# A change to a kernel

A Trainium2 kernel in raw Bass. Each change is traced through the code before it is run; then its result is given, and at the end why.

## The inputs

From the reference program:

~~~python
D_MODEL = 1024
BATCH = 1
SEQ = 256
DEPTH = 1
GRID_W = 64
CTX_LEN = 256
NORM_EPS = 1e-6
ROPE_BASE = 10000.0
MASK_VALUE = -1e30
DA_HEADS = 4
DA_HEAD_DIM = 64
Q_BLOCK = 128
WA_HEADS = 8
WA_KV_HEADS = 2
WA_GROUP = WA_HEADS // WA_KV_HEADS
WA_HEAD_DIM = 64
WINDOW = 128
BAND_BLOCK = WINDOW
QA_COLS = DA_HEADS * 2 * DA_HEAD_DIM
KA_COLS = DA_HEADS * 2 * DA_HEAD_DIM
VA_COLS = DA_HEADS * 2 * DA_HEAD_DIM
QB_COLS = WA_HEADS * WA_HEAD_DIM
KB_COLS = WA_KV_HEADS * WA_HEAD_DIM
VB_COLS = WA_KV_HEADS * WA_HEAD_DIM
IN_COLS = QA_COLS + KA_COLS + VA_COLS + QB_COLS + KB_COLS + VB_COLS
SPLIT_POINTS = [QA_COLS, QA_COLS + KA_COLS, QA_COLS + KA_COLS + VA_COLS,
                QA_COLS + KA_COLS + VA_COLS + QB_COLS,
                QA_COLS + KA_COLS + VA_COLS + QB_COLS + KB_COLS]
DA_OUT = DA_HEADS * 2 * DA_HEAD_DIM
WA_OUT = WA_HEADS * WA_HEAD_DIM
MIX_WIDTH = DA_OUT + WA_OUT
N_EXPERTS = 32
TOP_K = 4
D_EXPERT = 1024
SWIGLU_LIMIT = 7.0
MOBA_HEADS = 8
def setup_inputs(seed=0):
    out = dict(first_inputs(seed))
    for name, value in second_inputs(seed + 1).items():
        if name != "x":
            out[name + "_2"] = value
    return out
def setup_inputs(seed=0):
    import zlib
    import numpy as np
    out = dict(_drawn_inputs(seed))
    spreads = {}
    factors = {'norm1_g': 2.961,
     'lam_k1': 8.0,
     'lam_q2': 8.0,
     'sink': 64.0,
     'b_router': 3.815,
     'b_gate_up': 8.0,
     'b_down': 22.104,
     'norm_mem_2': 3.091,
     'ffn_conv_b_2': 3.446,
     'subln_g': 3.0,
     'swa_sinks_2': 4.478}
    for name, (base, spread) in spreads.items():
        noise = np.random.default_rng([zlib.crc32(name.encode()), seed]).standard_normal(out[name].shape)
        drawn = base * np.exp(spread * noise) if base else spread * noise
        out[name] = __import__('jax').numpy.asarray(drawn.astype(out[name].dtype))
    for name, factor in factors.items():
        out[name] = (out[name] * factor).astype(out[name].dtype)
    return out
~~~

## The kernel

This version passes the check below. Parts that the changes do not touch are left out, as marked.

~~~python
from contextlib import ExitStack
import numpy as np
import concourse.bass as bass
from concourse import mybir
F32 = mybir.dt.float32
F32R = mybir.dt.float32r
I32 = mybir.dt.int32
U32 = mybir.dt.uint32
ALU = mybir.AluOpType
ACT = mybir.ActivationFunctionType
AX = mybir.AxisListType
P = 128
D = 1024
KC = D // P
T = 256
TT = T // P
# ... lines 17 to 20 left out
MEM_SCALE = P ** -0.5
# ... lines 22 to 34 left out
SLOT = 4096
# ... lines 36 to 39 left out
PART = 1024
HI_PARTS = SLOT // PART
# ... lines 42 to 55 left out
AT_X = 0
# ... lines 57 to 69 left out
AT_H, AT_QMB, AT_KMB = 2048, 6144, 7168
# ... lines 71 to 77 left out
AT_POSTROW, AT_LASTROW = 17152, 19200
# ... lines 79 to 105 left out
def build(nc, io, out):
    ctx = ExitStack()
    with ctx:
# ... lines 109 to 118 left out
        w_high = sb("w_high", [P, HI_PARTS, KC, P], F32R)
# ... lines 120 to 136 left out
        sums_mix, roots_mix = sb("sums_mix", [P, 2, TT]), sb("roots_mix", [P, 2, TT])
        eps_mix = sb("eps_mix", [P, TT])
        sums_post, sums_ffn, sums_last = sb("sums_post", [P, TT]), sb("sums_ffn", [P, TT]), sb("sums_last", [P, TT])
        roots_post, roots_ffn, roots_last = sb("roots_post", [P, TT]), sb("roots_ffn", [P, TT]), sb("roots_last", [P, TT])
# ... lines 141 to 163 left out
        ps = ctx.enter_context(nc.psum_tensor("ps", [P, 8, 512], F32))
# ... lines 165 to 208 left out
        x_tm, diag = buf(AT_X, TT, D), buf(AT_DIAG, TT, P)
        g2_diag, g2_rows = buf(AT_G2D, KC, P), buf(AT_G2, 512)
        final_row, post_row, last_row = buf(AT_GROW, D), buf(AT_POSTROW, D), buf(AT_LASTROW, D)
        unread_tm = {"mix": buf(AT_S2, D), "post": buf(AT_QMB, D), "last": buf(AT_H, D)}
        step_tm = {"post": buf(AT_GME, TT, D), "last": buf(AT_UB, TT, D)}
# ... lines 214 to 259 left out
        g2_set, g2_mm, rows_in, x2_mm, z_set = (sem("g2_set"), sem("g2_mm"), sem("rows_in"), sem("x2_mm"),
                                                sem("z_set"))
        sum_set, diag_set, turn_mm, mo_mm = sem("sum_set"), sem("diag_set"), sem("turn_mm"), sem("mo_mm")
# ... lines 263 to 326 left out
        def split_after(n):
            free = [p for p in range(HI_PARTS, N_PARTS1) if LAST_JOB[p - HI_PARTS] == n]
# ... lines 329 to 332 left out
        def step_a(a):
            return (a // 4, a % 4) if a < N_DA else ((a - N_DA) % 2, (a - N_DA) // 2)
        def p_upto(a):
            return a + 1 if a < N_DA else N_DA + 2 * (a - N_DA + 1)
        TURNS = []
        for a in range(N_AT + 2):
            if 1 <= a <= N_AT:
                TURNS.append(("p", a - 1, 0))
                if a - 1 >= N_DA:
                    TURNS.append(("p", a - 1, 1))
        TURNS += [("y", 0, 0), ("y", 1, 0)]
        def turn(kind, a, c=0):
            return TURNS.index((kind, a, c))
        ADA_STEP = len(JOBS) - EARLY + 1
        ADA_STEPS = (4, 5, 7, 8, 10, 11, 13, 15)
        N_CHUNKS = 8
        CHUNKS_FROM = N_EXPERTS // 2 - 1 - N_CHUNKS
        def chunk(n):
            return ("k", n // 2, n % 2) if n < 4 else ("v", n // 2, n % 2)
        def memory_weights(i):
            return buf(AT_KVW[i], KC, 256)
        def ada_at(a):
            return 4 + ADA_STEPS.index(a) if a in ADA_STEPS else None
        C_JOBS = ([("qmb", 0), ("qmb", 1), ("kmb", 0), ("kmb", 1), ("vmb", 0), ("vmb", 1), ("qme", 0), ("qme", 1),
                   ("qsw", 0), ("qsw", 1), ("kvsw", 0)] + [("gate", i) for i in range(12)])
        C_EARLY, N_C = 6, 24
        BIAS_STEP = 13
        BR_STEP = 22
        def c_filler(a):
            return C_EARLY + a if a < 13 else (C_EARLY + a - 5 if 18 <= a < 22 else None)
        C_UNIT = {"qmb": 0, "kmb": 1, "vmb": 2, "qme": 3, "qsw": 4, "kvsw": 5}
        PARTS = []
        for name, i in C_JOBS:
            u = V_IN + (C_UNIT[name] if name != "gate" else 6 + i // 2)
            PARTS += [(u, 2 * P if name == "kvsw" else 512, 2 * (i % 2) + c) for c in range(2)]
        J_OUT = len(PARTS) // 2
        PARTS += [(V_OUT + k // 4, None, k % 4) for k in range(KC)]
        J_UP = len(PARTS) // 2
        PARTS += [(V_UP + n, 512, m) for n in range(FC // 2) for m in range(4)]
        J_DN = len(PARTS) // 2
        PARTS += [(V_DN + f // 4, None, f % 4) for f in range(FC)]
        N_JOBS = len(PARTS) // 2
        def part_of(n, of):
            c, width, i = PARTS[n]
            v = of[:, SLOT_C[c % RING2], :]
            if width is None:
                return v[:, PART * i:PART * i + PART].rearrange("p (k n) -> p k n", k=KC)
            return v[:, 0:KC * width].rearrange("p (k n) -> p k n", k=KC)[:, :, P * i:P * i + P]
        def part_hi(n):
            return w_high[:, n % HI_PARTS]
        def row_of(part, half):
            return part[:, 4 * half:4 * half + 4].rearrange("p k n -> p (k n)")
        def bank_c(j):
            return 4 + j if j < 2 else j % 2
# ... lines 387 to 392 stand in the diff
            kind, j, qt = (0, 2, 1)[a // 8], a % 8 // 2, a % 2
            return kind, j, qt, (T if kind == 2 else P * (qt + 1)), (1 if kind == 2 else 2)
        NORM1, NORM_CTX, NORM_MEM, NORM2, NORM_MIX, NORM_POST, NORM_FFN, NORM_LAST = range(8)
        def chain(engine, done):
            count = [0]
            def link(ins):
                count[0] += 1
                ins.then_inc(done, 1)
                engine.wait_ge(done, count[0])
            return link
        block = ctx.enter_context(nc.Block())
        freed = [(ada_mm, n + 1) for n in range(4)]
        freed += [(proj_mm, 1 + max(LAST_JOB[p] for p in range(N_PARTS1) if PARTS1[p][0] == U_IN + u)) for u in range(5)]
        freed += [(ada_mm, n + 1) for n in range(4, 12)] + [(out_mm, 2), (out_mm, 4)]
        freed_c = [(br_mm, 4 * (c - V_BR) + 4) if V_BR <= c < V_OUT
                   else (part_mm, 1 + max(n for n, part in enumerate(PARTS) if part[0] == c))
                   for c in range(len(second))]
        @block.sync
        def _(sp):
            def load(u, dst, src):
                at = SLOT_1[u]
                if at >= RING1:
                    sp.wait_ge(proj_mm, JOBS.index(("vb", 0)) + 1)
                elif at in SLOT_1[:u]:
                    sp.wait_ge(*freed[max(v for v in range(u) if SLOT_1[v] == at)])
                sp.dma_start(dst, src).then_inc(slot_full[at], 16)
            def pair_of(q, src, full):
                at = PAIRS[q]
                sp.dma_start(ring[:, at:at + 2, :].rearrange("p a n -> p (a n)"), src).then_inc(full[at], 16)
            def load_memory(i):
                sp.dma_start(memory_weights(i).rearrange("p k n -> p (k n)"), memory[i]).then_inc(kvw_in["kkvv"[i]], 16)
            def stream():
                def step(e, third):
                    sp.wait_ge(moe_units, e * UNITS_EXPERT - 2)
                    pair_of(0, w_gu[e, 1], slot_full)
                    sp.wait_ge(moe_units, e * UNITS_EXPERT - 1)
                    pair_of(1, w_dn[e - 1], slot_full)
                    sp.wait_ge(moe_units, e * UNITS_EXPERT)
                    pair_of(2, third, slot_full)
                def in_quarters(n, src):
                    q = n % 3
                    whole = ring[:, PAIRS[q]:PAIRS[q] + 2, :].rearrange("p a n -> p (a n)")
                    for i in range(4):
                        if i < 3:
                            sp.wait_ge(early_used, 3 * n + i + 1)
                        else:
                            sp.wait_ge(moe_units, n + 1)
                        at = slice(SLOT // 2 * i, SLOT // 2 * i + SLOT // 2)
                        sp.dma_start(whole[:, at], src[:, at]).then_inc(
                            quarter_in[q, i] if i < 3 else slot_full[PAIRS[q]], 16)
                for n, src in enumerate((w_gu[1, 1], w_dn[0], w_gu[2, 0])):
                    in_quarters(n, src)
                with sp.Fori(2, N_EXPERTS - 1) as e:
                    step(e, w_gu[e + 1, 0])
# ... lines 447 to 456 left out
            for u, src in enumerate(first):
                if u == U_IN:
                    at = SLOT_1[u]
                    sp.wait_ge(*freed[max(v for v in range(u) if SLOT_1[v] == at)])
                    for i in range(HI_PARTS):
                        of_part = slice(PART * i, PART * i + PART)
                        sp.dma_start(ring[:, at, of_part], src[:, of_part]).then_inc(
                            first_part_in[i] if i < HI_PARTS - 1 else slot_full[at], 16)
# ... lines 465 to 488 left out
            sp.dma_start(final_row, io["rows"][:, 0, :]).then_inc(rows_in, 16)
# ... lines 490 to 504 left out
            for t in range(TT):
                for half in range(2):
                    sp.wait_ge(o_set, 2 * t + half + 1)
                    at = slice(512 * half, 512 * half + 512)
                    sp.dma_start(out[:, t, at], x_tm[:, t, at]).then_inc(o_out, 16)
# ... lines 510 to 540 left out
        def _(pe):
# ... lines 542 to 547 left out
            def keep_warm(bank, count):
                for _ in range(count):
                    mm(ps[:, bank, 0:T], ident, cos, True, True)
# ... lines 551 to 582 left out
            def project(n):
# ... lines 584 to 598 left out
                if name == "va":
# ... lines 600 to 602 left out
                    w_hi = w_high[:, p % HI_PARTS:p % HI_PARTS + 2].rearrange("p c k n -> p k c n")
# ... lines 604 to 862 left out
            def round_pe():
# ... lines 864 to 894 left out
                    if pair is not None:
                        pe.wait_ge(s_ready, pair + 1)
                        gather(0, 2 * SLOTS)
                    pe.wait_ge(sgt_ready, e + 1)
                    if not last:
                        filled_pair(1, e + 1)
                    if 1 in early:
                        filled_early(1)
                    down(1, 0, last)
                    if pair is not None:
                        gathered(pair, False)
                        gather(1, 2 * SLOTS)
                    if n is not None:
                        memory_chunk(n)
                    down(1, 1, last)
                    if pair is not None:
                        gathered(pair, True)
                    if n is not None:
                        pe.wait_ge(kv_act, n + 1)
                pe.wait_ge(s_ready, 1)
                gather(0, 2 * SLOTS)
                gather(1, 2 * SLOTS, 3)
                add_biases(0)
                add_biases(1)
                pe.wait_ge(bgu_in, 16)
                biases(0)
                gathered(0, True)
                filled_pair(0, 1)
                gate_up(0, 0, 0, True)
                filled_pair(1, 1)
                gate_up(0, 1, 1, True)
                body(1, 1, 1, early=(0, 1))
                body(2, 0, None, early=(2,))
                with pe.Fori(1, CHUNKS_FROM) as i:
                    body(i * 2 + 1, 1, i + 1)
                    body(i * 2 + 2, 0, None)
                for n in range(N_CHUNKS):
                    i = CHUNKS_FROM + n
                    body(i * 2 + 1, 1, i + 1)
                    body(i * 2 + 2, 0, None, n)
                body(N_EXPERTS - 1, 1, None, last=True)
                turn_hidden(N_EXPERTS - 1)
                combined(N_EXPERTS - 2)
                turn_gates(N_EXPERTS - 1)
                pe.wait_ge(at_ready, N_EXPERTS)
                pe.wait_ge(sgt_ready, N_EXPERTS + 1)
                down(2, 0, True)
                down(2, 1, True)
                combined(N_EXPERTS - 1, x2_mm)
            pe.wait_ge(most_set, 1)
            count = pe.value_load(most_i[0:1, 0:1], min_val=0, max_val=T)
            round_pe()
            with pe.If(count > SLOTS):
                with pe.Fori(1, ROUNDS_MORE + 1) as r:
# ... lines 949 to 955 stand in the diff
                    pe.wait_ge(h_lo_set, 2 * KC + k - 3)
                for t in range(TT):
                    last = turned(x_tm, t, k)
                last.then_inc(turn_mm, 1)
            def columns(n, o, hi, lo):
                w_hi, w_lo = part_hi(n), part_of(n, ring_r)
                pe.wait_ge(w_lo_set, N_PARTS1 + n + 1)
                for k in range(KC):
                    if n == 0:
                        pe.wait_ge(h_lo_set, 2 * KC + k + 1)
                    if n == 2 * J_UP:
                        pe.wait_ge(h_lo_set, 3 * KC + k + 1)
                    last = split_product(o, w_hi[:, k, :], w_lo[:, k, :], hi[:, k, :], lo[:, k, :], k == 0, k == KC - 1)
                last.then_inc(part_mm, 1)
            def rows_of(n, o, hi, lo):
                w_hi, w_lo = part_hi(n), part_of(n, ring_r)
                pe.wait_ge(w_lo_set, N_PARTS1 + n + 1)
                for t in range(TT):
                    tok = slice(P * t, P * t + P)
                    for k in range(KC):
                        last = split_product(o[:, t], hi[:, k, tok], lo[:, k, tok], w_hi[:, k, :], w_lo[:, k, :], k == 0,
                                             k == KC - 1)
                last.then_inc(part_mm, 1)
            def project_c(j):
                name, i = C_JOBS[j]
                if j >= 2:
                    pe.wait_ge(c_act, j - 1)
                if name == "vmb":
                    pe.wait_ge(w_lo_set, N_PARTS1 + 2 * j + 2)
                    b = 2 * j % HI_PARTS
                    w_hi = w_high[:, b:b + 2].rearrange("p c k n -> p k c n")
                    w_lo = ring_r[:, SLOT_C[PARTS[2 * j][0] % RING2], :].rearrange("p (k n) -> p k n", k=KC)[:, :, T * i:T * i + T]
                    for t in range(TT):
                        tok = slice(P * t, P * t + P)
                        for k in range(KC):
                            last = split_product(ps[:, bank_c(j), T * t:T * t + T], x_hi[:, k, tok], h_lo[:, k, tok], w_hi[:, k],
                                                 w_lo[:, k], k == 0, k == KC - 1)
                    last.then_inc(part_mm, 2)
                    return
                for c in range(2):
                    n = 2 * j + c
                    if name == "kvsw" and c:
                        rows_of(n, ps[:, bank_c(j), T:2 * T].rearrange("p (t n) -> p t n", t=TT), x_hi, h_lo)
                    else:
                        columns(n, ps[:, bank_c(j), T * c:T * c + T], x_hi, h_lo)
            for n in range(C_EARLY):
                project_c(n)
            def scores_c(a):
                kind, j, qt, keys, heads = step_c(a)
                b = a % 2
                if a % 8 == 0:
                    pe.wait_ge(c_act, (C_EARLY, C_EARLY + 2, C_EARLY + 5)[a // 8])
                if a >= 2:
                    pe.wait_ge(c_exp, sum(step_c(s)[4] for s in range(a - 1)))
# ... lines 1010 to 1095 left out
            keep_warm(3, 15)
            pe.wait_ge(br_used, 12)
            for t in range(TT):
                pe.wait_ge(diag_set, TT + t + 1)
                for k in range(KC):
                    if t and k >= 4:
                        pe.wait_ge(h_lo_set, 3 * KC + k - 3)
                    last = turned(x_tm, t, k)
# ... lines 1104 to 1127 left out
        def _(act):
            A = nc.scalar.activation
            tables = [0]
            def load_table(func):
                at = tables[0]
                tables[0] += 1
                A(unread[:, at:at + 1], eps[0:1, 0:1], func)
            act.dma_start(small[:, 0:SMALL_FIRST], io["small"][:, 0:SMALL_FIRST]).then_inc(small_in, 16)
            act.dma_start(buckets[0:33], io["buckets"]).then_inc(bucket_in, 16)
            def square(norm, k, dst, src, scale=1.0):
                if k >= 2:
                    act.wait_ge(sq_used, KC * norm + k - 1)
                A(dst, src, ACT.Square, scale=scale).then_inc(sq_set, 1)
            act.wait_ge(ones_set, 3)
            load_table(ACT.Sigmoid)
            act.wait_ge(small_in, 16)
            A(csig[:], col("cvec"), ACT.Sigmoid).then_inc(csig_set, 1)
            load_table(ACT.Sqrt)
# ... lines 1146 to 1149 left out
            A(rope1[:, 0:T], ps[:, 7, 0:T], ACT.Sqrt, bias=eps[:, 0:1], scale=1.0 / D).then_inc(root_set, 1)
# ... lines 1151 to 1160 left out
            def split_hi1(p):
                u, _, m = PARTS1[p]
                if u == U_IN and m < HI_PARTS - 1:
# ... lines 1164 to 1166 left out
                if p >= HI_PARTS:
                    act.wait_ge(proj_mm, LAST_JOB[p - HI_PARTS] + 1)
# ... lines 1169 to 1182 left out
            for p in range(2, HI_PARTS):
# ... lines 1184 to 1193 left out
            A(nrm[:, 1], ps[:, 7, 0:T], ACT.Sqrt, bias=eps[:, 0:1], scale=1.0 / D).then_inc(root_set, 1)
# ... lines 1195 to 1225 left out
            for n in range(4, EARLY):
# ... lines 1227 to 1231 left out
                if n == MEM_JOB + 4:
                    act.wait_ge(mem_mm, 1)
                    A(nrm[:, 1], ps[:, 7, 0:T], ACT.Sqrt, bias=eps[:, 0:1], scale=1.0 / D).then_inc(root_set, 1)
            act.wait_ge(lam_set, 1)
            A(lamv[:, 2:4], lamv[:, 0:2], ACT.Exp).then_inc(lame_set, 1)
            act.wait_ge(subln_set, 1)
            act.wait_ge(bias_out, 16)
            def copy_turn(kind, s, c=0):
                act.wait_ge(pt_mm, turn(kind, s, c) + 1)
                src = ps[:, 2, :].rearrange("p (a b) -> p a b", a=4)
                if kind == "y":
                    A(yT[:, 0:4, P * s:P * s + P], src, ACT.Copy, scale=subln_s[:, 0:1]).then_inc(pt_set, 1)
# ... lines 1244 to 1252 left out
            for a in range(N_AT + 2):
                if a < N_AT:
# ... lines 1255 to 1258 left out
                    for c in range(2):
                        A(e_a[:, b, c], ps[:, 4 + 2 * b + c, :], ACT.Exp, bias=negm[:, b, c:c + 1], scale=QK_SCALE,
                          accum_out=esum[:, b, c:c + 1]).then_inc(exp_set, 1)
                    if a >= N_DA:
                        for c in range(2):
                            A(esink[:, b, c:c + 1], col("sink")[:, 2 * j + c:2 * j + c + 1], ACT.Exp,
# ... lines 1265 to 1269 left out
                if a == N_AT:
                    load_table(ACT.Sqrt)
# ... lines 1272 to 1300 left out
            A(roots_2[:], ps[:, 3, 64:66], ACT.Sqrt, bias=eps[:, 0:1], scale=1.0 / D).then_inc(root_set, 1)
            load_table(ACT.Exp)
            act.wait_ge(top_set, 1)
            for t in range(TT):
                A(top_e[:, t], top_v[:, t, 0:TOP_K], ACT.Exp, bias=top_n[:, t:t + 1],
                  accum_out=top_s[:, t:t + 1]).then_inc(tope_set, 1)
# ... lines 1307 to 1312 left out
            load_table(ACT.Sigmoid)
            def copy_gather(half, n, width, bank=2):
                act.wait_ge(gather_mm, n)
                for c in range(4):
                    k = 4 * half + c
                    last = A(xg[:, k, 0:width], ps[:, bank, P * c:P * c + width], ACT.Identity,
                             bias=modcol[:, 24 + k, 0:1], scale=scale2[:, k:k + 1])
                last.then_inc(x_ready, 1)
            def sigmoid(e):
                act.wait_ge(g_ready, e + 1)
                A(sig_e, g_e, ACT.Sigmoid, scale=SWIGLU_ALPHA).then_inc(sig_ready, 1)
# ... lines 1324 to 1337 left out
            def round_act():
                A(y_e, small[:, SMALL_AT["cos"][0]:SMALL_AT["cos"][0] + 512], ACT.Copy, scale=0.0).then_inc(y_ready, 1)
                A(sgt, cos, ACT.Copy, scale=0.0).then_inc(sgt_ready, 1)
# ... lines 1341 to 1356 left out
                    body(i * 2 + 2, None)
                for n in range(N_CHUNKS):
                    i = CHUNKS_FROM + n
                    body(i * 2 + 1, i + 1)
                    body(i * 2 + 2, None, n)
                body(N_EXPERTS - 1, None)
                copy_hidden(N_EXPERTS - 1)
                copy_gates(N_EXPERTS - 1)
            round_act()
            act.wait_ge(most_set, 1)
            with act.If(act.value_load(most_i[0:1, 0:1], min_val=0, max_val=T) > SLOTS):
                with act.Fori(1, ROUNDS_MORE + 1) as r:
                    more_act(r)
                act.wait_ge(more_done, ROUNDS_MORE * N_EXPERTS)
            load_table(ACT.Sqrt)
            def split_hi_part(n):
                act.wait_ge(slot_full[SLOT_C[PARTS[n][0] % RING2]], filled_c(PARTS[n][0]))
                if n >= HI_PARTS:
                    act.wait_ge(part_mm, n - HI_PARTS + 1)
                A(part_hi(n), part_of(n, ring), ACT.Copy).then_inc(w_hi_set, 1)
            def split_hi(j):
                split_hi_part(2 * j)
                split_hi_part(2 * j + 1)
            def copy_c(n):
                name, i = C_JOBS[n]
                act.wait_ge(part_mm, done(n))
                src = ps[:, bank_c(n), :]
                pair = src.rearrange("p (a b) -> p a b", a=2)
                if name == "gate":
                    A(gate[i // 4][:, 2 * (i % 4):2 * (i % 4) + 2], pair, ACT.Tanh, scale=0.5).then_inc(c_act, 1)
                    return
                if name == "kvsw":
                    for kv in range(2):
                        for half in range(2):
                            A(k_sw[HD * half:HD * half + HD, kv], ps[HD * kv:HD * kv + HD, bank_c(n), 0:T], ACT.Copy)
                    dst, src = v_sw, ps[:, bank_c(n), T:2 * T].rearrange("p (a b) -> p a b", a=2)
                elif name == "vmb":
                    dst, src = v_mb[:, :, T * i:T * i + T], pair
                else:
                    to = {"qmb": q_mb, "kmb": k_mb, "qsw": q_sw, "qme": q_me}[name]
                    dst, src = to[:, 2 * i:2 * i + 2], pair
                A(dst, src, ACT.Copy).then_inc(c_act, 1)
            def square_tm(stage, n, src, total, scale=1.0):
                if n:
                    act.wait_ge(sum_set, n)
                A(unread_tm[stage].rearrange("p (a b) -> p a b", a=2), src, ACT.Square, scale=scale,
                  accum_out=total).then_inc(sum_set, 1)
            def banks_tm(at):
                return ps[:, at:at + 2, :]
            def halves(x):
                return x.rearrange("p (a b) -> p a b", a=2)
            def turned_hi(k, g, before):
                act.wait_ge(turn_mm, before + k + 1)
                A(x_hi[:, k], chunk_bank(k), ACT.Copy, scale=g[:, k:k + 1]).then_inc(h_hi_set, 1)
# ... lines 1411 to 1427 stand in the diff
                    split_hi(n + 2)
            def copy_turn_c(s):
                kind, j, qt, keys, heads = step_c(s)
                nk = keys // P
                act.wait_ge(c_pt, s + 1)
                if s >= 2:
                    act.wait_ge(c_pv, s - 1)
                A(pT_c[s % 2][:, 0:heads, 0:nk, :], ps[:, 2, 0:P * heads * nk].rearrange("p (a b c) -> p a b c", a=heads, b=nk),
                  ACT.Copy).then_inc(c_pts, 1)
            for a in range(N_C + 2):
                if a < N_C:
                    kind, j, qt, keys, heads = step_c(a)
                    b = a % 2
                    act.wait_ge(c_max, a + 1)
                    if a >= 2:
                        act.wait_ge(c_pt, a - 1)
                    for c in range(heads):
                        src = s_c[:, b, c, 0:keys] if kind < 2 else ps[:, 4 + 2 * b, 0:keys]
                        A(e_c[:, b, c, 0:keys], src, ACT.Exp, bias=negm[:, b, c:c + 1],
                          scale=MEM_SCALE if kind == 2 else 1.0, accum_out=esum[:, b, c:c + 1]).then_inc(c_exp, 1)
                    if kind == 1:
                        for c in range(heads):
                            A(esink[:, b, c:c + 1], col("swa_sink")[:, 2 * j + c:2 * j + c + 1], ACT.Exp,
                              bias=negm[:, b, c:c + 1]).then_inc(c_sink, 1)
                if c_filler(a) is not None:
                    split_hi(c_filler(a) + 1)
                    copy_c(c_filler(a))
                if 1 <= a <= N_C:
                    copy_turn_c(a - 1)
                if a >= 2:
                    kind, j, qt, keys, heads = step_c(a - 2)
                    act.wait_ge(c_pv, a - 1)
                    A(oT[kind][:, j, P * qt:P * qt + P], ps[:, 3, 0:P], ACT.Copy).then_inc(c_pvs, 1)
            load_table(ACT.Sqrt)
            act.dma_start(post_row, io["rows"][:, 1, :]).then_inc(rows_in, 16)
            act.dma_start(last_row, io["rows"][:, 2, :]).then_inc(rows_in, 16)
            split_hi(J_OUT + 1)
            for i in range(4):
                act.wait_ge(mg_set, 4 + i + 1)
                A(x_hi[:, 2 * i:2 * i + 2], merged[:, 2 * i:2 * i + 2], ACT.Copy).then_inc(mg_hi_set, 1)
            def root_tm(done, sums, roots, t, twice=0):
                act.wait_ge(sum_set, done)
                A(roots[:, t:t + 1], sums[:, t:t + 1], ACT.Sqrt, bias=eps[:, twice:twice + 1],
                  scale=(4.0 if twice else 1.0) / D).then_inc(root_set, 1)
            for n in range(2, 5):
                split_hi(J_OUT + n)
            for t in range(TT):
                if t:
# ... lines 1476 to 1488 stand in the diff
                turned_hi(k, col("ffn_pre"), KC)
            def hidden_hi(n):
                act.wait_ge(f_set, n + 1)
                A(f_hi[:, 2 * n:2 * n + 2], fT[:, 2 * n:2 * n + 2], ACT.Copy).then_inc(f_hi_set, 1)
            for n in range(FC // 2):
                if n >= 2:
                    act.wait_ge(f_set, n - 1)
                for two in range(2):
                    act.wait_ge(part_mm, done(J_UP + 2 * n + two))
                    for c in range(2):
                        ch = FC * two + 2 * n + c
                        A((u_gate, u_val)[two][n % 2][:, c], ps[:, UP_BANK + 2 * (n % 2) + two, T * c:T * c + T], ACT.Identity,
                          bias=col("conv_b")[:, ch:ch + 1],
                          scale=col("conv_w")[:, 88 + ch:89 + ch]).then_inc(tap2_set, 1)
                    split_hi(J_UP + 2 * n + two + 2)
                act.wait_ge(conv_set, 2 * n + 1)
                if n >= 1:
                    act.wait_ge(f_set, n)
                A(gelu, u_gate[n % 2], ACT.Gelu_apprx_tanh).then_inc(gelu_set, 1)
                if n >= 1:
                    hidden_hi(n - 1)
            hidden_hi(FC // 2 - 1)
            for j in range(J_DN + 2, N_JOBS):
                split_hi(j)
# ... lines 1513 to 1520 stand in the diff
            link = chain(dve, dve_chain)
            dve.wait_ge(small_in, 16)
            dve.wait_ge(csig_set, 1)
            dve.wait_ge(cs_zero, 1)
            cvec = col("cvec").rearrange("p (k v) -> p k v", v=2)
            V.tensor_tensor(cs[:, :, 0:2], cvec, csig[:].rearrange("p (k v) -> p k v", v=2),
                            ALU.mult).then_inc(cs_set, 1)
            neg_lam = lamv[:, 1:2]
            dve.wait_ge(root_set, 1)
            link(V.reciprocal(r1[:, 0:T], rope1[:, 0:T]))
            for k in range(KC):
                last = V.tensor_tensor(hx[:, k, 0:T], xT[:, k], r1[:, 0:T], ALU.mult)
            link(last)
            rinv = nrm[:, 0]
            def inverse_rms(norm):
                dve.wait_ge(root_set, norm + 1)
                link(V.reciprocal(rinv, nrm[:, 1]))
            def times(dst, src, g):
                return V.scalar_tensor_tensor(dst, src, g, rinv, ALU.mult, ALU.mult)
            def ada_columns(n, bank):
                dve.wait_ge(ada_t, n + 1)
                src = ps[:, bank, 0:P].rearrange("p (j v) -> p j v", j=4)[:, :, 0:2]
                b_mod = col("b_mod")[:, 4 * n:4 * n + 4].unsqueeze(2).to_broadcast([P, 4, 2])
                V.tensor_tensor(modcol[:, 4 * n:4 * n + 4, :], src, b_mod, ALU.add).then_inc(ada_col, 1)
            def split_lo1(p):
                dve.wait_ge(w_hi_set, p + 1)
                V.tensor_tensor(part1(p, ring_r), part1(p, ring), part_hi(p).bitcast(F32),
                                ALU.subtract).then_inc(w_lo_set, 1)
            for n in range(3):
                ada_columns(n, COL_BANKS[n])
            split_lo1(0)
            ada_columns(3, COL_BANKS[3])
            dve.wait_ge(ada_col, 4)
            V.scalar_tensor_tensor(scale1[:], modcol[:, 8:16, :], 1.0,
                                   col("norm1_g").unsqueeze(2).to_broadcast([P, KC, 2]), ALU.add,
                                   ALU.mult).then_inc(scaled1, 1)
            dve.wait_ge(scaled1, 1)
            def normed_lo(k):
                dve.wait_ge(h_hi_set, k + 1)
                V.tensor_tensor(hx_lo[:, k, 0:T], hx[:, k, 0:T], hx_hi[:, k, 0:T].bitcast(F32),
                                ALU.subtract).then_inc(h_lo_set, 1)
            def modulated(k):
                V.tensor_scalar(hx[:, k, 0:T], hx[:, k, 0:T], scale1[:, k, 0:1], modcol[:, k, 0:1],
                                ALU.mult, ALU.add).then_inc(hx_x, 1)
            def context_scaled():
                dve.wait_ge(root_set, NORM_CTX + 1)
                link(V.reciprocal(r1[:, T:2 * T], nrm[:, 1]))
                for k in range(KC):
                    at = hx[:, k, T:2 * T]
                    V.scalar_tensor_tensor(at, at, scale1[:, k, 1:2], r1[:, T:2 * T], ALU.mult, ALU.mult).then_inc(hx_c, 1)
            def context_lo():
                for k in range(KC):
                    dve.wait_ge(h_hi_set, KC + k + 1)
# ... lines 1574 to 1802 left out
                with dve.Fori(0, N_EXPERTS) as e:
                    n = r * N_EXPERTS + e
                    dve.wait_ge(shifted, r)
                    one_hot(e, 0).then_inc(s_ready, 1)
                    selector(e)
                    gated(e)
                    dve.wait_ge(moe_units, n * UNITS_EXPERT + 2)
                    hidden_act(n, n + 2)
                    dve.wait_ge(moe_units, n * UNITS_EXPERT + 3)
                    V.tensor_tensor(y_e, ps[:, 3, :], g2_rows, ALU.mult).then_inc(y_ready, 1)
            def round_dve():
                def one_hots(e0):
                    one_hot(e0, 0)
                    one_hot(e0 + 1, 1).then_inc(s_ready, 1)
                one_hots(0)
                selector(0)
                gated(0, h_free)
                def expert(e, unit):
                    dve.wait_ge(moe_units, e * UNITS_EXPERT + unit)
                    hidden_act(e, e + 2, lambda: selector(e + 1))
                def next_pair(p):
                    dve.wait_ge(gather_mm, p * 2)
                    one_hots(p * 2)
                def scaled_down(e, unit):
                    dve.wait_ge(moe_units, e * UNITS_EXPERT + unit)
                    V.tensor_tensor(y_e, ps[:, 3, :], g2_rows, ALU.mult).then_inc(y_ready, 1)
                next_pair(1)
                expert(0, 2)
                with dve.Fori(0, N_EXPERTS // 2 - 1) as i:
                    expert(i * 2 + 1, 1)
                    gated(i * 2 + 1)
                    next_pair(i + 2)
                    scaled_down(i * 2, 5)
                    expert(i * 2 + 2, 1)
                    gated(i * 2 + 2)
                    scaled_down(i * 2 + 1, 5)
                expert(N_EXPERTS - 1, 1)
                gated(N_EXPERTS - 1)
                scaled_down(N_EXPERTS - 2, 5)
                scaled_down(N_EXPERTS - 1, 3)
            round_dve()
            dve.wait_ge(most_set, 1)
            with dve.If(dve.value_load(most_i[0:1, 0:1], min_val=0, max_val=T) > SLOTS):
                with dve.Fori(1, ROUNDS_MORE + 1) as r:
                    more_dve(r)
                dve.wait_ge(more_done, ROUNDS_MORE * N_EXPERTS)
            def split_lo_part(n):
                dve.wait_ge(w_hi_set, N_PARTS1 + n + 1)
                V.tensor_tensor(part_of(n, ring_r), part_of(n, ring), part_hi(n).bitcast(F32),
                                ALU.subtract).then_inc(w_lo_set, 1)
            def split_lo(j):
                split_lo_part(2 * j)
                split_lo_part(2 * j + 1)
            def banks_tm(at):
# ... lines 1857 to 1871 stand in the diff
            link(V.reciprocal(roots_mix[:], roots_mix[:]))
            for t in range(TT):
                V.tensor_scalar(diag[:, t], ident, roots_mix[:, 0, t:t + 1], None, ALU.mult).then_inc(diag_set, 1)
            def turned_lo(k, g, before):
# ... lines 1876 to 1883 stand in the diff
                V.tensor_scalar(x_tm[:, t], x_tm[:, t], roots_mix[:, 1, t:t + 1], None, ALU.mult)
            for n in range(C_EARLY):
                if n + 2 <= C_EARLY:
                    split_lo(n + 2)
                if n in (3, 4):
                    dve.wait_ge(bias_in, 16 * BIAS_LOADS)
                    flat = arena[:, AT_BIAS + 1536 * (n - 3):AT_BIAS + 1536 * (n - 2)]
                    link(V.stream_shuffle(flat, flat, reverse32))
            def maxima_c(a):
                kind, j, qt, keys, heads = step_c(a)
                b = a % 2
                banks = ps[:, 4 + 2 * b:4 + 2 * b + heads, 0:keys]
                if a == BIAS_STEP:
                    dve.wait_ge(sw_bias_in, 16 * BIAS_LOADS)
                    flat = arena[:, AT_BIAS:AT_BIAS + 8 * 384]
                    link(V.stream_shuffle(flat, flat, reverse32))
                dve.wait_ge(c_sc, a + 1)
                src = banks
                if kind < 2:
                    src = s_c[:, b, :, 0:keys]
                    link(V.scalar_tensor_tensor(src, banks, QK_SCALE, bias[:, 2 * j:2 * j + 2, P * qt:P * qt + keys],
                                                ALU.mult, ALU.add))
                link(V.tensor_reduce(mx[:, b, 0:heads], src, AX.X, ALU.max))
                if kind == 1:
                    link(V.tensor_tensor(mx[:, b], mx[:, b], col("swa_sink")[:, 2 * j:2 * j + 2], ALU.max))
                V.tensor_scalar(negm[:, b, 0:heads], mx[:, b, 0:heads], -MEM_SCALE if kind == 2 else -1.0, None,
                                ALU.mult).then_inc(c_max, 1)
            def normalise_c(s):
                kind, j, qt, keys, heads = step_c(s)
                b = s % 2
                dve.wait_ge(c_exp, sum(step_c(x)[4] for x in range(s + 1)))
                total = esum[:, b, 0:heads]
                if kind == 1:
                    dve.wait_ge(c_sink, 2 * (s - 15))
                    link(V.tensor_tensor(tot[:], esum[:, b], esink[:, b], ALU.add))
                    total = tot[:]
                link(V.reciprocal(rsum[:, b, 0:heads], total))
                for c in range(heads):
                    last = V.tensor_scalar(e_c[:, b, c, 0:keys], e_c[:, b, c, 0:keys], rsum[:, b, c:c + 1], None, ALU.mult)
                last.then_inc(c_p, 1)
            part = [buf(AT_E2 + 512 * b, 2, T) for b in range(2)]
            def merge(n):
                b, i = n // 4, n % 4
                chunks = slice(2 * i, 2 * i + 2)
                dve.wait_ge(br_mm, n + 1)
                src = ps[:, n % 2, :].rearrange("p (a b) -> p a b", a=2)
                dst = gate[0][:, chunks] if b == 0 else part[n % 2]
                V.scalar_tensor_tensor(dst, gate[b][:, chunks], 1.0, src, ALU.add, ALU.mult).then_inc(br_used, 1)
                if b:
                    dve.wait_ge(br_used, n + 1)
                    if b == 2:
                        dve.wait_ge(mg_set, n - 7)
                    V.tensor_tensor(merged[:, chunks], (gate[0] if b == 1 else merged)[:, chunks], part[n % 2],
                                    ALU.add).then_inc(mg_set, 1)
# ... lines 1938 to 1959 left out
            def step_of(stage, t, bank, roots, row, done, at=slice(0, D)):
                part_ = step_tm[stage][:, t, at]
                if at.stop - at.start == D:
                    src, dst, g = banks_tm(bank), halves(part_), halves(row)
# ... lines 1964 to 1966 left out
                V.tensor_tensor(x_tm[:, t, at], x_tm[:, t, at], part_, ALU.add).then_inc(done, 1)
            dve.wait_ge(rows_in, 48)
            for t in range(TT):
                dve.wait_ge(root_set, NORM_MIX + 2 + t)
                link(V.reciprocal(roots_post[:, t:t + 1], roots_post[:, t:t + 1]))
                step_of("post", t, 4 + 2 * t, roots_post, post_row, x3_set)
            split_lo_part(2 * J_UP + 2)
            for t in range(TT):
                dve.wait_ge(root_set, NORM_MIX + 2 + TT + t)
                link(V.reciprocal(roots_ffn[:, t:t + 1], roots_ffn[:, t:t + 1]))
                V.tensor_scalar(diag[:, t], ident, roots_ffn[:, t:t + 1], None, ALU.mult).then_inc(diag_set, 1)
            for k in range(KC):
                turned_lo(k, col("ffn_pre"), 3 * KC)
            split_lo_part(2 * J_UP + 3)
# ... lines 1981 to 2014 left out
            for t in range(TT):
                dve.wait_ge(root_set, NORM_MIX + 2 + 2 * TT + t)
                link(V.reciprocal(roots_last[:, t:t + 1], roots_last[:, t:t + 1]))
                for half in range(2):
                    step_of("last", t, 2 * t, roots_last, last_row, o_set, slice(512 * half, 512 * half + 512))
# ... lines 2020 to 2104 left out
~~~

## The check

Each version is built for the chip and then run in the instruction-level simulator with its race detector on. The run must end, and the outputs must be finite and agree with the reference within bounds. A version can fail by a data race, a semaphore race, a deadlock, NaN or inf, wrong values, a read of memory that it has not written, or a refusal by the build. The simulator fills memory that was never written with NaN and refuses most reads of bytes that still belong to an earlier tile. The race detector takes semaphore waits and drains, with what follows from them, as order. Queue order serves between TensorE's matmuls and transposes, except in the row-tile case below; on another engine it does not order a compute instruction's write after an earlier compute instruction's read, whatever the distance. It also counts as data races, when nothing orders them, two engines on one PSUM bank and 32-partition quadrant, reads included; two matmuls from different row tiles of one tiling mode into one bank and quadrant; and two Pool instructions in which different Q7 cores both read or both write the same 16 partitions, the cores being counted from each operand's start partition. A wait on an engine's compute instruction covers its earlier compute instructions. Most reads of SBUF or PSUM bytes last written under another tensor's name are refused, padding included.

## Change 1, to the kernel above

~~~diff
--- before.py
+++ after.py
@@ -387,6 +387,7 @@
         def chunk_bank(k):
             return ps[:, k % 4, T * (k // 4):T * (k // 4) + T]
         UP_BANK, DOWN_TAIL = 4, 4
+        MIX_SUMS = 2 * TT - 1
         def done(j):
             return 2 * j + 2
         def step_c(a):
@@ -949,7 +950,7 @@
                     more_pe(r)
             def turned(x, t, k):
                 return mm(chunk_bank(k)[:, P * t:P * t + P], x[:, t, P * k:P * k + P], diag[:, t, :], True, True)
-            keep_warm(3, 2)
+            keep_warm(3, 8)
             pe.wait_ge(diag_set, TT)
             for k in range(KC):
                 if k >= 4:
@@ -1411,17 +1412,19 @@
             for n in range(HI_PARTS - 1):
                 split_hi_part(n)
             for t in range(TT):
-                act.wait_ge(x2_mm, t + 1)
+                if t:
+                    act.wait_ge(z_set, 1)
+                else:
+                    act.wait_ge(x2_mm, 1)
                 square_tm("mix", t, banks_tm(4 + 2 * t), sums_mix[:, 1, t:t + 1])
-            for t in range(TT):
-                act.wait_ge(z_set, t + 1)
-                square_tm("mix", TT + t, halves(x_tm[:, t]), sums_mix[:, 0, t:t + 1])
+            act.wait_ge(z_set, TT)
+            square_tm("mix", TT, halves(x_tm[:, 0]), sums_mix[:, 0, 0:1])
             act.wait_ge(ms_set, 1)
             A(roots_mix[:], roots_mix[:], ACT.Sqrt).then_inc(root_set, 1)
-            load_table(ACT.Exp)
-            split_hi_part(HI_PARTS - 1)
             for k in range(KC):
                 turned_hi(k, col("mix_pre"), 0)
+            split_hi_part(HI_PARTS - 1)
+            load_table(ACT.Exp)
             for n in range(C_EARLY):
                 copy_c(n)
                 if n + 2 <= C_EARLY:
@@ -1476,13 +1479,13 @@
                     act.wait_ge(part_mm, 2 * J_OUT + KC)
                 else:
                     act.wait_ge(mo_mm, 1)
-                square_tm("post", 2 * TT + t, banks_tm(4 + 2 * t), sums_post[:, t:t + 1], scale=0.5)
-                root_tm(2 * TT + t + 1, sums_post, roots_post, t, twice=1)
+                square_tm("post", MIX_SUMS + t, banks_tm(4 + 2 * t), sums_post[:, t:t + 1], scale=0.5)
+                root_tm(MIX_SUMS + t + 1, sums_post, roots_post, t, twice=1)
             split_hi_part(2 * J_UP + 2)
             for t in range(TT):
                 act.wait_ge(x3_set, t + 1)
-                square_tm("post", 3 * TT + t, halves(x_tm[:, t]), sums_ffn[:, t:t + 1])
-                root_tm(3 * TT + t + 1, sums_ffn, roots_ffn, t)
+                square_tm("post", MIX_SUMS + TT + t, halves(x_tm[:, t]), sums_ffn[:, t:t + 1])
+                root_tm(MIX_SUMS + TT + t + 1, sums_ffn, roots_ffn, t)
             load_table(ACT.Gelu_apprx_tanh)
             split_hi_part(2 * J_UP + 3)
             for k in range(KC):
@@ -1513,8 +1516,8 @@
             load_table(ACT.Sqrt)
             for t in range(TT):
                 act.wait_ge(y_mm, t + 1)
-                square_tm("last", 4 * TT + t, banks_tm(2 * t), sums_last[:, t:t + 1])
-                root_tm(4 * TT + t + 1, sums_last, roots_last, t)
+                square_tm("last", MIX_SUMS + 2 * TT + t, banks_tm(2 * t), sums_last[:, t:t + 1])
+                root_tm(MIX_SUMS + 2 * TT + t + 1, sums_last, roots_last, t)
         @block.vector
         def _(dve):
             V = nc.vector
@@ -1857,15 +1860,19 @@
                 return ps[:, at:at + 2, :]
             def halves(x):
                 return x.rearrange("p (a b) -> p a b", a=2)
-            split_lo_part(0)
-            split_lo_part(1)
             dve.wait_ge(rows_in, 16)
-            for t in range(TT):
-                dve.wait_ge(sum_set, t + 1)
-                V.tensor_tensor(halves(x_tm[:, t]), banks_tm(4 + 2 * t), halves(final_row), ALU.mult).then_inc(z_set, 1)
-            dve.wait_ge(sum_set, 2 * TT)
+            dve.wait_ge(x2_mm, 2)
+            V.tensor_tensor(halves(x_tm[:, 1]), banks_tm(6), halves(final_row), ALU.mult).then_inc(z_set, 1)
+            dve.wait_ge(sum_set, 1)
+            V.tensor_tensor(halves(x_tm[:, 0]), banks_tm(4), halves(final_row), ALU.mult).then_inc(z_set, 1)
+            dve.wait_ge(z_set, TT)
+            V.scalar_tensor_tensor(unread_tm["post"], x_tm[:, 1], 1.0, x_tm[:, 1], ALU.mult, ALU.mult,
+                                   accum_out=sums_mix[:, 0, 1:2]).then_inc(z_set, 1)
+            dve.wait_ge(sum_set, TT)
             V.tensor_scalar(roots_mix[:, 1], sums_mix[:, 1], 1.0 / D, EPS, ALU.mult, ALU.add)
             link(V.tensor_scalar(eps_mix[:], sums_mix[:, 1], EPS / D, EPS * EPS, ALU.mult, ALU.add))
+            dve.wait_ge(sum_set, MIX_SUMS)
+            dve.wait_ge(z_set, TT + 1)
             V.scalar_tensor_tensor(roots_mix[:, 0], sums_mix[:, 0], 1.0 / D, eps_mix[:], ALU.mult,
                                    ALU.add).then_inc(ms_set, 1)
             dve.wait_ge(root_set, NORM_MIX + 1)
@@ -1876,8 +1883,11 @@
                 dve.wait_ge(h_hi_set, before + k + 1)
                 V.scalar_tensor_tensor(h_lo[:, k], chunk_bank(k), g[:, k:k + 1], x_hi[:, k].bitcast(F32), ALU.mult,
                                        ALU.subtract).then_inc(h_lo_set, 1)
+            split_lo_part(0)
             for k in range(KC):
                 turned_lo(k, col("mix_pre"), 2 * KC)
+                if k == 3:
+                    split_lo_part(1)
             for n in range(2, HI_PARTS):
                 split_lo_part(n)
             for t in range(TT):
~~~

### Trace

1. The hunks in order.
 - `MIX_SUMS = 2 * TT - 1` is new; TT = 2, so it is 3.
 - PE: `keep_warm(3, 2)` becomes `keep_warm(3, 8)`, on bank 3.
 - ACT: the second mix square waits on `z_set` 1 instead of `x2_mm` 2. The squares of `x_tm` shrink from two to one. The Exp table load and `split_hi_part(3)` move behind the eight `turned_hi`.
 - ACT: the post, ffn and last stages are rebased on `MIX_SUMS` for `sum_set`.
 - DVE: the products run t = 1 first, and a `scalar_tensor_tensor` with `accum_out` takes over one square and writes `unread_tm["post"]`. `split_lo_part(0)` moves ahead of the `turned_lo` loop and `split_lo_part(1)` into it.

2. Does the `sum_set` count still agree everywhere? The mix calls use n = 0, 1, 2, and each increments once, giving 3. Post uses n = 3, 4 with root waits 4, 5. Ffn uses n = 5, 6 with waits 6, 7. Last uses n = 7, 8 with waits 8, 9. Each `act.wait_ge(sum_set, n)` equals the number of earlier increments. The DVE waits are 1, TT = 2 and MIX_SUMS = 3, all of which are reached. The counts are consistent.

3. Now `z_set`. DVE increments it after the t = 1 product (1), the t = 0 product (2) and the accumulating op (3). ACT waits for 1 before its second square and for TT = 2 before its third. DVE waits for 2 before reading `x_tm[:, 1]` and for TT + 1 = 3 before using the sum. Only DVE increments it, so a threshold has one meaning.

4. Can ACT and DVE wait on each other for ever? ACT's first square needs only `x2_mm` 1 and gives `sum_set` 1. DVE's first product needs `rows_in` 16 and `x2_mm` 2 and gives `z_set` 1. ACT's second then runs. DVE's second needs `sum_set` 1, already produced by a square that does not depend on DVE. ACT's third needs `z_set` 2 and `sum_set` 2. DVE then sees 3 and 3, and sets `ms_set`. There is no cycle.

5. PSUM banks during that exchange. The Trainium skill's PSUM page makes ScalarE and VectorE reads of one bank and quadrant a collision. ACT square 0 reads banks 4 and 5 while DVE product 1 reads 6 and 7: disjoint. ACT square 1 reads 6 and 7 only after `z_set` 1, so DVE has left them. DVE product 0 reads 4 and 5 only after `sum_set` 1, so ACT has left them. The removed `x2_mm` 2 wait on ACT follows from `z_set` 1, since DVE waited for it. Bank access is closed.

6. The SBUF writes now happen without the old `split_lo_part` waits, which also ordered DVE after ACT's round. What covers `x_tm[:, 1]`? `x2_mm` 2 comes from the final PE work, which follows `pe.wait_ge(at_ready, N_EXPERTS)` and `pe.wait_ge(sgt_ready, N_EXPERTS + 1)`; these appear to cover ACT's final round copies. The bodies of `combined`, `copy_hidden` and `copy_gates` are left out. ACT's printed work afterwards is a table load, splits from `ring` to `w_high`, and squares into AT_S2. In the overflow branch both engines wait for `more_done`.

7. The new scratch is `unread_tm["post"]`, 1024 words from `AT_QMB` = 6144 up to `AT_KMB` = 7168. Can it collide with the query tensor or an earlier tenant? DVE's own earlier reads are covered by `dve.wait_ge(z_set, TT)`, a wait on its own later instructions; PE's earlier work by `x2_mm` 2. The next tenant, apparently `q_mb`, is written by `copy_c(0)` after `part_mm`, which follows the turns and thus `diag_set`; DVE had waited for `z_set` 3 before `ms_set`. The later ACT use as scratch is further along the same chain. Nothing reads the scratch output here.

8. Operands of the new op. Both tensor inputs are `x_tm[:, 1]`, [128, 1024] in SBUF, so the two inputs start in one quadrant and the different-quadrant hang does not arise. The scalar is immediate 1.0. The output has 1024 elements and `sums_mix[:, 0, 1:2]` is [P, 1] F32. `x_tm[:, 1]` was written by product 1 and waited for. Does `accum_out` sum on this op? ACT's form does; the skill's vector page speaks of ops that also write out an accumulator but does not list this builder's forms or its reduction. That point remains a residual doubt, not a shown fault.

9. Filling of `sums_mix`: [0, 0] by ACT's third square, [0, 1] by DVE, [1, 0:2] by ACT's first two. `roots_mix[:, 1]` and `eps_mix` read row 1 after `sum_set` 2. Row 0 is read after `sum_set` 3 and `z_set` 3, and `eps_mix` is covered by `link`. ACT's Sqrt waits for `ms_set`, which covers the earlier write of `roots_mix[:, 1]` too. All four cells are written before use.

10. The moved splits. ACT still makes parts 0, 1, 2 before the squares and part 3 after the turns, so `w_hi_set` order is unchanged. DVE makes low parts 0, then 1 after k = 3, then 2 and 3; `w_lo_set` order is unchanged too. For k = 0, ACT needs `turn_mm` 1 and DVE `h_hi_set` 1. For k = 4, PE needs `h_lo_set` 2KC + 1, given by `turned_lo(0)`. For k = 7 it needs 2KC + 4, given by `turned_lo(3)`, before `split_lo_part(1)`. `split_lo_part(3)` waits for an ACT split that follows only the turns. No cycle, and the bank reuse k % 4 stays guarded.

11. `split_lo_part(0)` now precedes `turned_lo(0)`, but its high half was issued before the squares, so it cannot hold up PE's turns indefinitely. Moving the Exp load past `ACT.Copy` is harmless: the skill's ScalarE page puts copy in every table set, and `copy_c` for the first six jobs is Copy as well.

12. The six extra warm matmuls write bank 3. Is another engine there? DVE's last printed read of bank 3 is `scaled_down(N_EXPERTS - 1, 3)`, whose `y_e` feeds the PE combination before `x2_mm`. The mix products use banks 4 to 7. The turn for k = 3 overwrites bank 3 from the same PE queue, and consumers wait on `turn_mm`.

13. Weighing: counts, banks and moved splits all close. The riskiest new access is DVE's squared write over 6144 to 7168 with its accumulator; `dve.wait_ge(z_set, TT)` orders what precedes it and `dve.wait_ge(z_set, TT + 1)` what follows. The accumulator's reduction and unseen arena tenants are the residual risk. The forecast is a pass.

Verdict before the run: it passes the check (chance of passing: 82 in 100).

### Result

The version passed the check. It also gave the right result on a Trainium2 chip.

## Why change 1 passed

A near version failed with a data race:

~~~text
PsumBankConflict: PSUM bank conflict (core 0): Activation READ(ps) and the earlier DVE READ(ps) both use PSUM bank 4, partitions 0-31, and nothing orders them: the earlier instruction is DVE instruction #623 and engine Activation is only synchronized with DVE instructions through #622.
Prior Instruction I-9640 : DVE TensorTensor wait:S[x2_mm]>=1 out=[dt.float32@arena_set:[[25088, 128], [1, 1024]]] in=[dt.float32@ps_set+2048:[[4096, 128], [1, 1024]], dt.float32@arena_set+15360:[[25088, 128], [1, 1024]]] op=AluOpType.mult  update:S[z_set]++1
[cut]
~~~

From that version to this one:

~~~diff
--- before.py
+++ after.py
@@ -1413,7 +1413,10 @@
                 split_hi_part(n)
             for t in range(TT):
-                act.wait_ge(x2_mm, t + 1)
+                if t:
+                    act.wait_ge(z_set, 1)
+                else:
+                    act.wait_ge(x2_mm, 1)
                 square_tm("mix", t, banks_tm(4 + 2 * t), sums_mix[:, 1, t:t + 1])
-            act.wait_ge(z_set, 1)
+            act.wait_ge(z_set, TT)
             square_tm("mix", TT, halves(x_tm[:, 0]), sums_mix[:, 0, 0:1])
             act.wait_ge(ms_set, 1)
@@ -1859,7 +1862,8 @@
                 return x.rearrange("p (a b) -> p a b", a=2)
             dve.wait_ge(rows_in, 16)
-            for t in range(TT):
-                dve.wait_ge(x2_mm, t + 1)
-                V.tensor_tensor(halves(x_tm[:, t]), banks_tm(4 + 2 * t), halves(final_row), ALU.mult).then_inc(z_set, 1)
+            dve.wait_ge(x2_mm, 2)
+            V.tensor_tensor(halves(x_tm[:, 1]), banks_tm(6), halves(final_row), ALU.mult).then_inc(z_set, 1)
+            dve.wait_ge(sum_set, 1)
+            V.tensor_tensor(halves(x_tm[:, 0]), banks_tm(4), halves(final_row), ALU.mult).then_inc(z_set, 1)
             dve.wait_ge(z_set, TT)
             V.scalar_tensor_tensor(unread_tm["post"], x_tm[:, 1], 1.0, x_tm[:, 1], ALU.mult, ALU.mult,
~~~

The easiest place to break is PSUM banks 4 to 7: ACT squares the same banks that DVE multiplies by `final_row`. The skill's PSUM page decides it: ScalarE and VectorE may not use one bank and quadrant at once, reads included. The message applies the same rule.

In this version the engines work crosswise. ACT's first square reads banks 4 and 5 after `act.wait_ge(x2_mm, 1)`, while DVE's first product reads `banks_tm(6)`, banks 6 and 7. Each then crosses over only after the other's increment: ACT by `act.wait_ge(z_set, 1)`, DVE by `dve.wait_ge(sum_set, 1)`. Neither first step waits for the other engine's, so no cycle arises.

The near version gave DVE only `dve.wait_ge(x2_mm, t + 1)` and ACT `act.wait_ge(x2_mm, t + 1)`, both starting at t = 0. The message shows it: DVE I-9640 waits `S[x2_mm]>=1` and reads `ps_set+2048`, which is 4 × 512, bank 4; an Activation read of bank 4 is unordered with it. The Activation instruction is not named; likely the first mix square.

In the kernel before the change, `dve.wait_ge(sum_set, t + 1)` put each product behind its own square.

The trace in hindsight. The forecast was right. Step 5 decided it: it names both crossovers and the waits `z_set` 1 and `sum_set` 1, and the near run failed exactly where these are absent. The counts in steps 2 and 3 recount correctly. Step 10 is false in "DVE `h_hi_set` 1": `turned_lo(k, col("mix_pre"), 2 * KC)` passes `before` = 2 * KC, so `dve.wait_ge(h_hi_set, before + k + 1)` waits for 2KC + 1 = 17 at k = 0; the step's other counts recount correctly.

Step 12 is false in "DVE's last printed read of bank 3 is `scaled_down(N_EXPERTS - 1, 3)`": `more_dve` reads `ps[:, 3, :]` later when its branch is taken, and `turned_lo(3)` reads `chunk_bank(3)`, bank 3, later still.

Steps 6, 7 and 12 lean on left-out lines, with "appear to cover" and "apparently `q_mb`". The pass and the chip result settle step 8's doubt that `accum_out` gives the needed sum.

To carry over. When two engines read the same PSUM results and a wait between them is replaced by waits on the producer, list each engine's banks step by step and find the cross-engine wait before each shared bank, even if both only read.
